# A change to a kernel

A Trainium2 kernel in raw Bass. Each change is traced through the code before it is run; then its result is given, and at the end why.

## The inputs

From the reference program:

~~~python
D_MODEL = 1024
BATCH = 1
SEQ = 512
DEPTH = 2
DEC_BATCH = 8
DEC_SEQ = 4
PAST_LEN = 1024
PAGE_SIZE = 128
HEAD_DIM = 64
A_HEADS = D_MODEL // 128
A_WIDTH = A_HEADS * HEAD_DIM
A_LORA_W = 64
A_LORA_A = 64
A_SHIFT = 3 * A_WIDTH + A_LORA_W + A_LORA_A
A_GN_EPS = 64e-5
B_HEADS = D_MODEL // 128
B_WIDTH = B_HEADS * HEAD_DIM
B_BIAS_INIT = -6.0
C_WINDOWS = (128, 512, 2048)
C_DILATIONS = (1, 4, 16)
C_GROUPS = 3
C_HEADS = (3 * D_MODEL) // 512
C_WIDTH = C_HEADS * HEAD_DIM
C_QKV = C_GROUPS * C_WIDTH
ROPE_THETA = 10000.0
NORM_EPS = 1e-6
Q_BLOCK = 128
IN_SIZES = (A_SHIFT, A_WIDTH, 3 * B_WIDTH, B_WIDTH, 3 * C_QKV, C_WIDTH, 3 * D_MODEL)
D_IN = A_SHIFT + A_WIDTH + 3 * B_WIDTH + B_WIDTH + 3 * C_QKV + C_WIDTH + 3 * D_MODEL
kernel_name = 'hybrid_rwkv7_stickbreak_dilated_step'
~~~

The reference program's inputs, by name, type and shape:

~~~text
x_prompt: float32 [1, 512, 1024]
x_sample: float32 [8, 4, 1024]
state_a_wkv: float32 [2, 8, 8, 64, 64]
state_a_shift: float32 [2, 8, 1664]
cache_b_k: float32 [2, 80, 128, 8, 64]
cache_b_v: float32 [2, 80, 128, 8, 64]
cache_c1_kv: float32 [2, 8, 128, 2, 6, 64]
cache_c2_kv: float32 [2, 8, 512, 2, 6, 64]
cache_c3_kv: float32 [2, 8, 1024, 2, 6, 64]
page_table: int32 [8, 8]
norm_w: float32 [2, 1024]
w_in: float32 [2, 1024, 11136]
a_mu: float32 [2, 1664]
a_w0: float32 [2, 512]
a_w2: float32 [2, 64, 512]
a_a0: float32 [2, 512]
a_a2: float32 [2, 64, 512]
a_kk: float32 [2, 512]
a_ka: float32 [2, 512]
a_rk: float32 [2, 8, 64]
a_gn_w: float32 [2, 512]
a_gn_b: float32 [2, 512]
b_bias: float32 [2, 8]
c_qnorm: float32 [2, 64]
c_knorm: float32 [2, 64]
w_br_a: float32 [2, 512, 1024]
w_br_b: float32 [2, 512, 1024]
w_br_c: float32 [2, 384, 1024]
w_out: float32 [2, 1024, 1024]
~~~

## The kernel

This version passes the check below. Parts that the changes do not touch are left out, as marked.

~~~python
import itertools
from contextlib import ExitStack
import numpy as np
import concourse.bass as bass
from concourse import mybir
F32 = mybir.dt.float32
F32R = mybir.dt.float32r
I32 = mybir.dt.int32
ALU = mybir.AluOpType
ACT = mybir.ActivationFunctionType
AX_X = mybir.AxisListType.X
P = 128
# ... lines 13 to 15 left out
A_HEADS, B_HEADS, C_HEADS, C_GROUPS = 8, 8, 6, 3
# ... lines 17 to 23 left out
NT = SEQ + NDEC
# ... lines 25 to 58 left out
C_UNITS = [(g, p, which) for g in range(C_GROUPS - 1) for p in range(3) for which in range(3)]
C_UNITS += [(C_GROUPS - 1, p, which) for p in range(3) for which in range(2)] + [(C_GROUPS - 1, p, 2) for p in range(3)]
plan("gate_a", [("w_in", ZA0 + j * P, P, KT) for j in range(4)])
plan("proj_c", [("w_in", (CQ0, CK0, CV0)[which] + g * C_WIDTH + p * P, P, KT) for g, p, which in C_UNITS])
# ... lines 63 to 155 left out
def build(nc, I, O):
    ctx = ExitStack()
    with ctx:
        uid = [0]
        def sb(name, shape, dt=F32, c=ctx):
            uid[0] += 1
            return c.enter_context(nc.sbuf_tensor(f"{name}_{uid[0]}", shape, dt))
# ... lines 163 to 198 left out
        def store(eng, dst, src, stored=None):
            stores[0] += stored is None
            eng.dma_start(dst, src).then_inc(out_stored if stored is None else stored, 16)
# ... lines 202 to 222 left out
        L = {k: v[l] for k, v in I.items() if len(v.shape) > 1 and v.shape[0] == DEPTH and k not in CONST_W and k != "resident"}
# ... lines 224 to 379 left out
        def keep_cache(sp, i, batches=range(DEC_BATCH)):
            for b in batches:
                src, dst = L[f"cache_c{i + 1}_kv"][b], O[f"c{i + 1}_kv_sample"][l][b]
                stay = dst.shape[0] - DEC_SEQ
                flat = lambda x: x.rearrange("r k h d -> (r k h d)").rearrange("(s x) -> s x", s=16)
                sp.dma_start(flat(dst[0:stay]), flat(src[src.shape[0] - stay:])).then_inc(copies_done, 16)
# ... lines 386 to 388 left out
        e.I, e.O, e.L, e.l, e.K = I, O, L, l, K
        e.sb, e.sem, e.ps, e.ident, e.x_split = sb, sem, ps, ident, x_split
# ... lines 391 to 406 left out
def stage_norm(nc, c, e):
# ... lines 408 to 419 left out
    with nc.Block() as block:
        @block.sync
        def _(sp):
            sp.wait_ge(e.sample_first, 16)
            sp.dma_start(sample[:, :], e.y_rows[TT]).then_inc(sample_in, 16)
            for name, (a, b) in PRM.items():
                src = e.L[name]
                src = src.rearrange("h d -> (h d)") if len(src.shape) == 2 else src
                sp.dma_start(rows[a:b, :], src.rearrange("(r c) -> r c", c=P)).then_inc(prm_in, 16)
# ... lines 429 to 462 left out
        def _(v):
# ... lines 464 to 467 left out
            def scale(i):
# ... lines 469 to 480 left out
            for i in range(8):
                if i < 5:
                    mean(i)
                if 1 <= i < 6:
                    scale(i - 1)
# ... lines 486 to 503 left out
def stage_rwkv(nc, c, e):
# ... lines 505 to 511 left out
    def halves(x):
        return x.rearrange("p (h t) -> p h t", h=2)
# ... lines 514 to 527 left out
    c2 = ExitStack()
# ... lines 529 to 543 left out
    with nc.Block() as block:
# ... lines 545 to 552 left out
        def _(pe):
# ... lines 554 to 558 left out
            def lora(j):
# ... lines 560 to 564 left out
                for which in range(2):
                    u = 2 * j + which
                    if u >= 2:
                        pe.wait_ge(sig_done, u - 1)
                    R = slice(64 * which, 64 * which + 64)
# ... lines 570 to 602 left out
        def _(a):
# ... lines 604 to 606 left out
            for s, j in enumerate(A_TILES):
                o = e.unit_wait(a)
                a.activation(halves(pa[:, j]), o[:, :, 0:HALF], ACT.Identity, scale=ommu[:, j:j + 1])
# ... lines 610 to 616 left out
                if 2 <= s < 6:
# ... lines 618 to 621 left out
                    a.activation(b3[:, n], k_[:, n], ACT.Identity, scale=column("a_kk", n))
                    a.activation(B0[:, n], k_[:, n], ACT.Square, scale=column("a_kk", n)).then_inc(kk_sq, 1)
                if 4 <= s < 8:
                    n = s - 4
                    for which, (dst, pn) in enumerate(((B1, "a_w0"), (b2, "a_a0"))):
                        u = 2 * n + which
                        a.wait_ge(lora_mm, u + 1)
                        a.activation(halves(dst[:, n]), spare(u), ACT.Sigmoid, bias=column(pn, n)).then_inc(sig_done, 1)
                    a.wait_ge(sig_done, 2 * n + 2)
                    a.activation(B4[:, n], b2[:, n], ACT.Identity, scale=column("a_ka", n), bias=omka[:, n:n + 1]).then_inc(k_factor, 1)
# ... lines 632 to 635 left out
        def _(v):
# ... lines 637 to 654 left out
            for s, j in enumerate(A_TILES):
# ... lines 656 to 671 left out
                if s == 10:
                    for n in range(4):
                        v.wait_ge(kk_mm, n + 2)
                        i = v.tensor_tensor(halves(b3[:, n]), spare(n + 1), halves(b3[:, n]), ALU.mult)
# ... lines 676 to 689 left out
    c2 = ExitStack()
# ... lines 691 to 696 left out
    with nc.Block() as block:
# ... lines 698 to 705 left out
        def _(pe):
# ... lines 707 to 733 left out
            for ck in range(NCHUNK):
                u, q, t = 5 + ck, ck % 2, slice(ck * CHUNK, (ck + 1) * CHUNK)
                pe.wait_ge(tr_taken, u - 1)
                for j in range(4):
                    for src, at_half in ((k_, q), (b2, 1 - q)):
                        i = pe.matmul(ps[64 * at_half:64 * at_half + 64, u % 2, j * P:(j + 1) * P], src[:, j, t], e.ident[:, :],
# ... lines 740 to 751 left out
        def _(a):
            a.activation(E1, B1, ACT.Exp, scale=-DECAY_RATE).then_inc(e1, 1)
            a.activation(E2, B4, ACT.Exp, scale=DECAY_RATE).then_inc(e2, 1)
            a.wait_ge(e2, 1)
            a.activation(B4, B4, ACT.Exp, scale=-DECAY_RATE).then_inc(e3, 1)
# ... lines 757 to 773 left out
        def _(v):
# ... lines 775 to 793 left out
            for kind, src in enumerate((b2, k_)):
                v.tensor_tensor(keys_s[:, kind].rearrange("p j (b t) -> p j b t", t=4), src[:, :, SEQ:NT].rearrange("p j (b t) -> p j b t", t=4),
                                pc[:, :, 8:16].unsqueeze(3).to_broadcast([P, 4, 8, 4]), ALU.mult).then_inc(be_done, 1)
            for j in range(4):
                v.wait_ge(rk_mm, j + 1)
                v.tensor_tensor(halves(e.yb[:, j]), spare(j), halves(v_[:, j]), ALU.mult).then_inc(bonus_done, 1)
# ... lines 800 to 805 left out
    c2 = ExitStack()
    NF = 4
    W = 4 * CHUNK
    S = [[e.sb(f"inv{f}_{n}", [P, 2 * W if n == "y" and f == 8 % NF else W], c=c2) for n in ("x", "xt", "lt", "mt", "y", "lm")]
         for f in range(NF)]
# ... lines 811 to 976 left out
def _rwkv_sequence(nc, c, e, pa, b2, b3, T, pc):
# ... lines 978 to 981 left out
    c2 = ExitStack()
# ... lines 983 to 1011 left out
    with nc.Block() as block:
# ... lines 1013 to 1025 left out
        def _(pe):
            def scores(ck):
# ... lines 1028 to 1030 left out
                for p, hh in HEADS:
                    for src, half in ((kap, q), (b2, 1 - q)):
                        last = pe.matmul(ps[rows(half), AT_BANK + hh, p * CHUNK:(p + 1) * CHUNK], src[rows(hh), p, t], rho[rows(hh), p, t],
                                         start=True, stop=True)
                last.then_inc(at_mm, 1)
            def sample_scores():
                for p, hh in HEADS:
                    for kind, src in enumerate((b2, kap)):
                        row = 64 * hh + 32 * kind
                        last = pe.matmul(ps[row:row + 32, X_BANK, p * NDEC:(p + 1) * NDEC], src[rows(hh), p, SEQ:NT], rho[rows(hh), p, SEQ:NT],
# ... lines 1041 to 1132 left out
        def _(a):
# ... lines 1134 to 1147 left out
            for kind, src in enumerate((g1, rho)):
                for to in range(2):
                    for hh in range(2):
                        i = a.copy(dg[rows(to), :, 2 * kind + hh, :], src[rows(hh), 0:4, SEQ:NT])
# ... lines 1152 to 1238 left out
def stage_stick_breaking(nc, c, e):
# ... lines 1240 to 1274 left out
    c2 = ExitStack()
# ... lines 1276 to 1285 left out
    halves = lambda x: x.rearrange("p (h t) -> p h t", h=2)
    with nc.Block() as block:
# ... lines 1288 to 1360 left out
        def _(v):
            split.weights_lo(v, 0)
            split.weights_lo(v, 1)
            def centre(j):
                v.wait_ge(mean_mm, j + 1)
                v.scalar_tensor_tensor(halves(ya[:, j]), pair(j), -1.0 / HD, halves(ya[:, j]), ALU.mult, ALU.add).then_inc(centred, 1)
            def scale(n):
# ... lines 1368 to 1370 left out
                v.scalar_tensor_tensor(halves(ya[:, j]), pair(n + 1), e.prm[:, w:w + 1], halves(ya[:, j]), ALU.mult,
                                       ALU.mult).then_inc(scaled, 1)
            for s in range(8):
# ... lines 1374 to 1385 left out
                if s in (5, 6):
                    scale(2 * (s - 5))
                    scale(2 * (s - 5) + 1)
# ... lines 1389 to 1401 left out
    c2 = ExitStack()
# ... lines 1403 to 1415 left out
    with nc.Block() as block:
# ... lines 1417 to 1495 left out
        def _(a):
# ... lines 1497 to 1504 left out
            def logs(h, part):
# ... lines 1506 to 1511 left out
                a.activation(b0, b0, ACT.Exp, scale=-1.0).then_inc(exp_done[part], 1)
# ... lines 1513 to 1573 left out
    c2 = ExitStack()
# ... lines 1575 to 1628 left out
    with nc.Block() as block:
# ... lines 1630 to 1642 left out
        def _(pe):
            def turn(i, blocks):
                if i >= NT_BANKS:
                    pe.wait_ge((takeA, takeD)[(i - NT_BANKS) % 2], (i - NT_BANKS) // 2 + 1)
                for j, (src, m) in enumerate(blocks):
                    last = pe.transpose(ps[0:m, T_BANK + i % NT_BANKS, j * P:(j + 1) * P], src, e.ident[:, :])
# ... lines 1649 to 1652 left out
            def turn_keys(ch):
                slot_full(pe, ch)
                for j in range(4):
                    turn(4 * ch + j, [(slot(ch)[:, j, p * P:(p + 1) * P], P) for p in range(4)])
            def turn_weights(half):
# ... lines 1658 to 1660 left out
                for r in range(2):
                    turn(i0 + r, [(w[:, (4 * r + j) * P:(4 * r + j + 1) * P], P) for j in range(4)])
                turn(i0 + 2, [(w[:, PAST_LEN:NK], NDEC)])
# ... lines 1664 to 1714 left out
        def _(a):
            A = e.cA
            def logs_of(half, step):
# ... lines 1718 to 1721 left out
                elif step == 1:
                    A(a, a.activation(s[:, :], s[:, :], ACT.Exp, scale=-1.0))
# ... lines 1724 to 1750 left out
            take(a, a.copy, NKR + 2, takeA)
            for step in range(3):
                logs_of(1, step)
            gate_silus(VALUES[0], VALUES[0] + 3)
            weights_of(1)
            gate_silus(VALUES[0] + 3, VALUES[0] + 2 + TURN_AFTER_VALUES)
            take(a, a.copy, NKR + 4, takeA)
            gate_silus(VALUES[0] + 2 + TURN_AFTER_VALUES, VALUES[1] + 2 + OWN_AFTER_VALUES)
            sample_out(0)
            gate_silus(VALUES[1] + 2 + OWN_AFTER_VALUES, VALUES[1] + 1 + N_PAGES)
            sample_out(1)
        @block.vector
        def _(v):
            D = e.cD
            D(v, v.tensor_tensor(own[:, 0:8], e.bias_b[:, :], K["rowhead"][:, :], ALU.mult))
            D(v, v.tensor_reduce(rowbias[:, :], own[:, 0:8], AX_X, ALU.add))
            D(v, v.memset(ones[:, :], 1.0))
            def scores_of(half):
                z = zb[half]
                v.wait_ge(z_mm, 8 * (half + 1))
                v.tensor_scalar(z[:, 0:PAST_LEN], ps[:, Z_BANK:Z_BANK + 2, :].rearrange("p a b -> p (a b)"), rowbias[:, 0:1], None, ALU.add)
                D(v, v.tensor_scalar(z[:, PAST_LEN:NK], ps[:, NEW_BANK, NDEC * half:NDEC * (half + 1)], rowbias[:, 0:1], None, ALU.add))
                v.sem_inc(z_done, 1)
            def rests_of(half, step):
                z, s = zb[half], sp_[half]
                new = slice(32 * half, 32 * half + 32)
                if step == 0:
                    v.wait_ge(ln_done, half + 1)
                    D(v, v.scalar_tensor_tensor(s[:, :], z[:, :], 0.0, s[:, :], ALU.max, ALU.add))
                    D(v, v.tensor_tensor(s[:, PAST_LEN:NK], s[:, PAST_LEN:NK], K["bnew"][:, new], ALU.mult))
                elif step == 1:
                    D(v, v.tensor_tensor_scan(s[:, ::-1], ones[:, :].to_broadcast([P, NK]), s[:, ::-1], 0.0, ALU.mult, ALU.add))
                else:
                    D(v, v.tensor_tensor(z[:, :], z[:, :], s[:, :], ALU.subtract))
                    v.tensor_tensor(z[:, PAST_LEN:NK], z[:, PAST_LEN:NK], K["bnewneg"][:, new], ALU.add).then_inc(r_done, 1)
            def gate_branches(first, last):
                for place in range(first, last):
                    for f in tiles.ends(place):
                        gate_branch(v, f)
            def own_rows(half):
                v.wait_ge(y_mm, N_PAGES * (half + 1))
                if half:
                    v.wait_ge(f_mm, 1)
                v.tensor_tensor(own[:, :].rearrange("p (h d) -> p h d", d=HD), ps[:, Y_BANK[half], :].rearrange("p (h d) -> p h d", d=HD),
                                K["rowhead"][:, :].unsqueeze(2).to_broadcast([P, 8, HD]), ALU.mult).then_inc(own_done, 1)
            RESTS_AFTER = (4 * 12 + 1, 4 * 12 + 3, 4 * 13 + 3)
            split.weights_lo(v, 0)
            gate_branches(0, 1)
            for i in range(1, NKR, 2):
                if i == 5:
                    split.weights_lo(v, 1)
                if i % 4 == 1 and i >= 8:
                    gate_branches(i // 4 - 1, i // 4)
                take(v, v.tensor_copy, i, takeD)
                if i == 4 * 9 + 1:
                    scores_of(0)
                if i in RESTS_AFTER:
                    rests_of(0, RESTS_AFTER.index(i))
            scores_of(1)
            take(v, v.tensor_copy, NKR + 1, takeD)
            gate_branches(NCH - 1, NCH + 1)
            for step in range(3):
                rests_of(1, step)
            gate_branches(VALUES[0], VALUES[0] + 2 + TURN_AFTER_VALUES)
            take(v, v.tensor_copy, NKR + 3, takeD)
            take(v, v.tensor_copy, NKR + 5, takeD)
            gate_branches(VALUES[0] + 2 + TURN_AFTER_VALUES, VALUES[1])
            own_rows(0)
            gate_branches(VALUES[1], VALUES[1] + 1 + N_PAGES)
            own_rows(1)
    c2.close()
def stage_windows(nc, c, e):
    yc = e.yc = e.sb("yc", [P, 3, NT])
    ps, K = e.ps, e.K
    G, CH = C_GROUPS, C_HEADS
    kTn, qTn = [e.sb(n, [P, G * 3, NDEC], c=c) for n in ("ck_new_t", "cq_new_t")]
    vn = e.sb("cv_new", [NDEC, G, C_WIDTH], c=c)
    c1 = ExitStack()
    qT, kT = e.sb("cq", [P, G * 3, NT], c=c1), e.sb("ck", [P, G * 3, NT], c=c1)
    cv = e.sb("cv", [P, G, 5, C_WIDTH], c=c1)
# ... lines 1831 to 1838 stand in the diff
        e.sem("c_" + s) for s in ("const_in", "raw", "square", "swapped", "aux_mm", "var", "root", "cos", "sin", "inverse", "rot_sum",
                                  "finished", "copied")]
    aux_taken = [e.sem(f"c_aux_taken{i}") for i in range(2)]
    k_stored = [e.sem(f"c_k_stored{i}") for i in range(2)]
    halves = lambda x: x.rearrange("p (h t) -> p h t", h=2)
    def turns_at(n):
        keys = [n - 3] if n >= 3 and C_UNITS[n - 3][2] == 1 else []
        values = [n - 2] if n >= 2 and C_UNITS[n - 2][2] == 2 else []
        return keys + values
    AUX = {}
    for n in range(len(C_UNITS) + 2):
        if 1 <= n <= len(C_UNITS) and C_UNITS[n - 1][2] < 2:
            AUX["sum", n - 1] = len(AUX)
        for u in turns_at(n):
            AUX["turn", u] = len(AUX)
    N_QK = [sum(which < 2 for _, _, which in C_UNITS[:n]) for n in range(len(C_UNITS) + 1)]
    N_KV = [sum(which > 0 for _, _, which in C_UNITS[:n]) for n in range(len(C_UNITS) + 1)]
    N_K = [sum(which == 1 for _, _, which in C_UNITS[:n]) for n in range(len(C_UNITS) + 1)]
    def aux(i):
        return ps[:, 4 + 2 * (i % 2):6 + 2 * (i % 2)]
    def store_new(sp, g, kv, p, rows, stored, cols):
        keep = min(WINDOWS[g], SEQ)
        tiles = keep // P
        d = e.O[f"c{g + 1}_kv_prompt"][e.l, 0][:, kv].rearrange("(i p) h d -> p i (h d)", p=P)[:, :, p * P:(p + 1) * P]
        e.store(sp, d, rows[:, TT - tiles:TT, cols], stored)
        out = e.O[f"c{g + 1}_kv_sample"][e.l]
        n = out.shape[1]
        d = out[:, n - DEC_SEQ:n, kv].rearrange("b t h d -> b t (h d)")[:, :, p * P:(p + 1) * P]
        e.store(sp, d, rows[0:NDEC, TT, cols], stored)
    def destination(n):
        g, p, which = C_UNITS[n]
        return (qT, kT)[which][:, 3 * g + p]
    def token_rows(n):
        g, p, which = C_UNITS[n]
        if which == 1:
            return turned_k[N_K[n] % 2], slice(0, P)
        return cv[:, g], slice(p * P, (p + 1) * P)
    with nc.Block() as block:
        @block.sync
        def _(sp):
            for i, name in enumerate(("c_qnorm", "c_knorm")):
                for hh in range(2):
                    sp.dma_start(nw[64 * hh:64 * hh + 64, i:i + 1], e.L[name].rearrange("(d o) -> d o", o=1)).then_inc(const_in, 16)
            sp.dma_start(cos[:, :], e.I["rot_cos"]).then_inc(const_in, 16)
            sp.dma_start(sin[:, :], e.I["rot_sin"]).then_inc(const_in, 16)
            first = PLAN["proj_c"][0]
            for n, (g, p, which) in enumerate(C_UNITS):
                e.load_chunks(sp, first + n + RING, first + n + RING + 1)
                if n % 3 == 2 and n < 3 * DEC_BATCH:
                    e.keep_cache(sp, 1, [n // 3])
                if n >= 4:
                    store_unit = n - 4
                    g, p, which = C_UNITS[store_unit]
                    if which == 1:
                        rows, cols = token_rows(store_unit)
                        sp.wait_ge(copied, N_KV[store_unit + 1])
                        store_new(sp, g, 0, p, rows, k_stored[N_K[store_unit] % 2], cols)
                    if which == 2:
                        rows, cols = token_rows(store_unit)
                        sp.wait_ge(copied, N_KV[store_unit + 1])
                        store_new(sp, g, 1, p, rows, None, cols)
            for store_unit in range(len(C_UNITS) - 4, len(C_UNITS)):
                g, p, which = C_UNITS[store_unit]
                rows, cols = token_rows(store_unit)
                if which:
                    sp.wait_ge(copied, N_KV[store_unit + 1])
                    store_new(sp, g, which - 1, p, rows, k_stored[N_K[store_unit] % 2] if which == 1 else None, cols)
            for i in range(2):
                sp.wait_ge(k_stored[i], 16 * 2 * ((N_K[-1] + 1 - i) // 2))
        @block.tensor
        def _(pe):
            def aux_begin(kind, n):
                i = AUX[kind, n]
                if i >= 2:
                    pe.wait_ge(aux_taken[i % 2], i // 2)
                return aux(i)
            def head_sums(n):
                pe.wait_ge(sq_done, N_QK[n + 1])
                o = aux_begin("sum", n)
                for h in range(2):
                    last = pe.matmul(o[:, h, 0:HALF], K["bones"][:, :], squ[n % 3][:, h * HALF:(h + 1) * HALF], start=True, stop=True)
                last.then_inc(aux_mm, 1)
            def turn(n):
                _, _, which = C_UNITS[n]
                if which == 1:
# ... lines 1924 to 1930 stand in the diff
                last.then_inc(aux_mm, 1)
            for n in range(len(C_UNITS) + 2):
                if n < len(C_UNITS):
                    split.channel_tile(pe, split.chunks[n], 0)
                if 1 <= n <= len(C_UNITS) and C_UNITS[n - 1][2] < 2:
                    head_sums(n - 1)
                for u in turns_at(n):
                    turn(u)
        @block.scalar
        def _(a):
            split.weights_hi(a, 0)
            split.weights_hi(a, 1)
            a.wait_ge(const_in, 16 * 6)
            for n in range(len(C_UNITS) + 2):
# ... lines 1945 to 1967 stand in the diff
                if 1 <= n <= len(C_UNITS) and C_UNITS[n - 1][2] < 2:
                    r = squ[(n - 1) % 3]
                    a.wait_ge(var_done, N_QK[n])
                    a.activation(r[:, :], r[:, :], ACT.Sqrt).then_inc(root_done, 1)
                for u in turns_at(n):
                    rows, cols = token_rows(u)
                    i = AUX["turn", u]
                    k = N_K[u]
                    a.wait_ge(aux_mm, i + 1)
                    if C_UNITS[u][2] == 1 and k >= 2:
                        a.wait_ge(k_stored[k % 2], 16 * 2 * (k // 2))
                    a.copy(rows[:, 0:4, cols], aux(i)[:, 0, :].rearrange("p (i t) -> p i t", i=4))
                    a.copy(rows[0:NDEC, 4, cols], aux(i)[0:NDEC, 1, 0:P]).then_inc(copied, 1)
                    a.wait_ge(copied, N_KV[u + 1])
                    a.sem_inc(aux_taken[i % 2], 1)
        @block.vector
        def _(v):
            split.weights_lo(v, 0)
            split.weights_lo(v, 1)
            v.wait_ge(const_in, 16 * 6)
            for n in range(len(C_UNITS) + 1):
                u = n - 1
# ... lines 1990 to 1996 stand in the diff
                    v.wait_ge(var_done, q)
                    v.sem_inc(aux_taken[i % 2], 1)
                    v.wait_ge(swap_done, q)
                    v.tensor_tensor(d, swap[u % 2][:, :], sin[:, :], ALU.mult).then_inc(sin_done, 1)
                    v.wait_ge(sin_done, q)
                    v.wait_ge(cos_done, q)
                    v.tensor_tensor(d, d, x[:, :], ALU.add).then_inc(rot_sum, 1)
                if n < len(C_UNITS):
                    split.weights_lo(v, n + 2)
                if rotated:
                    v.wait_ge(root_done, q)
                    v.reciprocal(r[:, :], r[:, :]).then_inc(inv_done, 1)
                    v.wait_ge(inv_done, q)
                    v.wait_ge(rot_sum, q)
                    v.scalar_tensor_tensor(d, d, QK_SCALE if C_UNITS[u][2] == 0 else 1.0, r[:, :], ALU.mult, ALU.mult).then_inc(finished, 1)
            v.wait_ge(finished, N_QK[-1])
        @block.gpsimd
        def _(g):
# ... lines 2015 to 2021 stand in the diff
    masks = {k: e.sb(k, [P, CONST_W[k]], c=c1) for k in LOCAL_MASKS}
    masks_in = e.sem("c_masks_in")
    c2 = ExitStack()
    S = [e.sb(f"cs{i}", [P, 2, 10, P], c=c2) for i in range(2)]
    PT = e.sb("c_pt", [P, 2, 10, P], c=c2)
    diag = e.sb("c_diag", [P, 2, 2, P], c=c2)
    ones = e.sb("c_ones", [P, HD], c=c2)
    scale = e.sb("c_scale", [P, P], c=c2)
    tops = e.sb("c_tops", [P, 2, 2, 3], c=c2)
    nmax, den, rden = [e.sb("c_" + n, [P, 2, 2], c=c2) for n in ("nmax", "den", "rden")]
    (s_mm, s_take, mx_done, p_done, rd_done, dg_done, r_mm, p_take, sc_take, v_take) = [e.sem("cp_" + s) for s in
        ("s_mm", "s_take", "max", "p", "rden", "diag", "round_mm", "p_take", "scale_take", "v_take")]
    units = [(qt, p) for qt in range(TT) for p in range(3)]
    def keys(qt):
        return [(1, k) for k in range(qt + 1)] + [(2, k) for k in range(qt + 1)] + [(0, k) for k in range(max(qt - 1, 0), qt + 1)]
    rounds = []
    p_rounds, v_round = {}, {}
    for n in range(len(units) + 1):
        if n:
            v_round[n - 1] = len(rounds)
            rounds.append(("v", n - 1, []))
        if n < len(units):
            both = [(hh, j) for hh in range(2) for j in range(len(keys(units[n][0])))]
            p_rounds[n] = range(len(rounds), len(rounds) + (len(both) + 3) // 4)
            rounds += [("p", n, both[b:b + 4]) for b in range(0, len(both), 4)]
    def wait_taken(pe, i):
        kind = rounds[i][0]
        pe.wait_ge(p_take if kind == "p" else v_take, sum(x[0] == kind for x in rounds[:i + 1]))
    with nc.Block() as block:
        @block.sync
        def _(sp):
            for k in LOCAL_MASKS:
                sp.dma_start(masks[k][:, :], e.I[k]).then_inc(masks_in, 16)
            e.stores_done(sp)
        @block.tensor
        def _(pe):
            def scores(n):
                qt, p = units[n]
                if n:
                    pe.wait_ge(s_take, n)
                for bank, g in enumerate((1, 2, 0)):
                    k0 = max(qt - 1, 0) if g == 0 else 0
                    for hh in range(2):
                        R = slice(64 * hh, 64 * hh + 64)
                        last = pe.matmul(ps[:, 3 * hh + bank, 0:(qt + 1 - k0) * P], qT[R, 3 * g + p, qt * P:(qt + 1) * P],
                                         kT[R, 3 * g + p, k0 * P:(qt + 1) * P], start=True, stop=True)
                last.then_inc(s_mm, 1)
            def turn_round(i):
                _, n, blocks = rounds[i]
                bank = ps[:, 6 + i % 2, :]
                if i >= 2:
                    wait_taken(pe, i - 2)
                for x, (hh, j) in enumerate(blocks):
                    last = pe.transpose(bank[:, x * P:(x + 1) * P], S[n % 2][:, hh, j, :], e.ident[:, :])
                last.then_inc(r_mm, 1)
            def value_round(n):
                i = v_round[n]
                qt, p = units[n]
                bank = ps[:, 6 + i % 2, :]
                if i >= 2:
                    wait_taken(pe, i - 2)
                wait_taken(pe, p_rounds[n][-1])
                pe.wait_ge(dg_done, n + 1)
                kb = keys(qt)
                for hh in range(2):
                    R = slice(64 * hh, 64 * hh + 64)
                    pe.matmul(bank[R, P:2 * P], ones[:, :], diag[:, n % 2, hh, :], start=True, stop=True)
                for j, (g, kt) in enumerate(kb):
                    for hh in range(2):
                        R, h = slice(64 * hh, 64 * hh + 64), 2 * p + hh
                        last = pe.matmul(bank[R, 0:P], cv[:, g, kt, h * HD:(h + 1) * HD], PT[:, hh, j, :],
                                         start=(j == 0), stop=(j == len(kb) - 1))
                last.then_inc(r_mm, 1)
            scores(0)
            for n in range(len(units) + 1):
                if n + 1 < len(units):
                    scores(n + 1)
                if n:
                    value_round(n - 1)
                if n < len(units):
# ... lines 2102 to 2132 left out
        def _(v):
# ... lines 2134 to 2155 left out
            def outputs(n):
# ... lines 2157 to 2161 left out
                v.tensor_copy(scale[:, :], bank[:, P:2 * P]).then_inc(sc_take, 1)
                v.wait_ge(sc_take, n + 1)
                v.tensor_tensor(yc[:, p, qt * P:(qt + 1) * P], bank[:, 0:P], scale[:, :], ALU.mult).then_inc(v_take, 1)
# ... lines 2165 to 2182 left out
    c2 = ExitStack()
# ... lines 2184 to 2218 left out
    def gate_silu(a, f):
# ... lines 2220 to 2222 left out
        a.activation(halves(gate[:, f % 2]), ps[:, 0:2, 0:HALF], ACT.Silu).then_inc(e.taken(), 1)
# ... lines 2224 to 2247 left out
    with nc.Block() as block:
        @block.sync
        def _(sp):
            for k in DECODE_MASKS:
                sp.dma_start(masks[k][:, :], e.I[k]).then_inc(masks_in, 16)
            for i, (kv, half, (g, r, _)) in enumerate(loads):
# ... lines 2254 to 2260 left out
                src = e.L[f"cache_c{g + 1}_kv"][4 * half:4 * half + 4, :, kv]
                if g == 0:
                    sp.dma_start(s[:, :, :], src.rearrange("b r h d -> r b (h d)")).then_inc(sm, 16)
                elif g == 1:
                    sp.dma_start(s[:, :, :], src.rearrange("b (j r) h d -> r j b (h d)", r=4)[r]).then_inc(sm, 16)
                else:
                    for n in range(2):
                        sp.dma_start(s[64 * n:64 * n + 64, :, :], src.rearrange("b (j r) h d -> r j b (h d)", r=16)[r + n]).then_inc(sm, 16)
        @block.tensor
        def _(pe):
# ... lines 2271 to 2289 left out
            def turn(n):
# ... lines 2291 to 2298 left out
            turn(0)
            for n in range(2 * NB):
                if n + 1 < 2 * NB:
                    turn(n + 1)
# ... lines 2303 to 2436 left out
def stage_output(nc, c, e):
# ... lines 2438 to 2448 left out
    halves = lambda x: x.rearrange("p (h t) -> p h t", h=2)
# ... lines 2450 to 2454 left out
    with nc.Block() as block:
# ... lines 2456 to 2484 left out
        def _(a):
            def take(u, func):
                a.wait_ge(e.products_done, u + 1)
                a.activation(halves(gate[:, u % 2]), e.pair(u)[:, :, 0:HALF], func).then_inc(e.products_taken[u % 2], 1)
# ... lines 2489 to 2510 left out
        def _(v):
# ... lines 2512 to 2521 left out
            for jj in range(4):
                for i in range(3):
                    n = 3 * jj + i
                    split.weights_lo(v, 2 * n + 2)
                    for s in range(2):
# ... lines 2527 to 2531 left out
                        v.tensor_tensor(halves(dst), e.pair(b)[:, :, 0:HALF], halves(gate[:, b % 2]), ALU.mult).then_inc(e.products_taken[b % 2], 1)
# ... lines 2533 to 2585 left out
~~~

## The check

Each version is built for the chip and then run in the instruction-level simulator with its race detector on. The run must end, and the outputs must be finite and agree with the reference within bounds. A version can fail by a data race, a semaphore race, a deadlock, NaN or inf, wrong values, a read of memory that it has not written, or a refusal by the build. The simulator fills memory that was never written with NaN and refuses most reads of bytes that still belong to an earlier tile.

## Change 1, to the kernel above

~~~diff
--- before.py
+++ after.py
@@ -1831,8 +1831,8 @@
     c2 = ExitStack()
     cos, sin = [e.sb(k, [P, NT], c=c2) for k in ROTATION]
     nw = e.sb("c_norm_w", [P, 2], c=c2)
-    raw, swap = [[e.sb(f"c_{n}{i}", [P, NT], c=c2) for i in range(2)] for n in ("raw", "swapped")]
-    squ = [e.sb(f"c_squared{i}", [P, NT], c=c2) for i in range(3)]
+    swap = [e.sb(f"c_swapped{i}", [P, NT], c=c2) for i in range(2)]
+    raw, squ = [[e.sb(f"c_{n}{i}", [P, NT], c=c2) for i in range(3)] for n in ("raw", "squared")]
     turned_k = [e.sb(f"c_k_tok{i}", [P, 5, P], c=c2) for i in range(2)]
     split = e.Split(list(range(*PLAN["proj_c"])), c2, P)
     (const_in, raw_done, sq_done, swap_done, aux_mm, var_done, root_done, cos_done, sin_done, inv_done, rot_sum, finished, copied) = [
@@ -1924,7 +1924,7 @@
                     pe.wait_ge(finished, N_QK[n + 1])
                 else:
                     pe.wait_ge(raw_done, n + 1)
-                src = destination(n) if which == 1 else raw[n % 2]
+                src = destination(n) if which == 1 else raw[n % 3]
                 o = aux_begin("turn", n)
                 for i, (t0, m) in enumerate(TOK_TILES):
                     last = pe.transpose(o[0:m, i // 4, i % 4 * P:(i % 4 + 1) * P], src[:, t0:t0 + m], e.ident[:, :])
@@ -1945,23 +1945,25 @@
                 if n < len(C_UNITS):
                     which = C_UNITS[n][2]
                     o = e.unit_wait(a)[:, :, 0:HALF]
-                    if n >= 2:
-                        if C_UNITS[n - 2][2] < 2:
-                            a.wait_ge(rot_sum, N_QK[n - 1])
+                    if n >= 3:
+                        if C_UNITS[n - 3][2] < 2:
+                            a.wait_ge(rot_sum, N_QK[n - 2])
                         else:
-                            a.wait_ge(aux_mm, AUX["turn", n - 2] + 1)
+                            a.wait_ge(aux_mm, AUX["turn", n - 3] + 1)
                     if which < 2:
-                        a.activation(halves(raw[n % 2][:, :]), o, ACT.Identity, scale=nw[:, which:which + 1]).then_inc(raw_done, 1)
+                        a.activation(halves(raw[n % 3][:, :]), o, ACT.Identity, scale=nw[:, which:which + 1]).then_inc(raw_done, 1)
                         if n >= 3 and C_UNITS[n - 3][2] < 2:
                             a.wait_ge(finished, N_QK[n - 2])
                         a.activation(halves(squ[n % 3][:, :]), o, ACT.Square).then_inc(sq_done, 1)
+                        if n >= 2:
+                            a.wait_ge(sin_done, N_QK[n - 1])
                         for r in range(0, P, 32):
                             own, other = slice(r, r + 32), slice(r ^ 32, (r ^ 32) + 32)
                             i = a.activation(halves(swap[n % 2][own, :]), o[other], ACT.Identity, scale=nw[other, which:which + 1])
                         i.then_inc(swap_done, 1)
                         a.wait_ge(swap_done, N_QK[n + 1])
                     else:
-                        a.copy(halves(raw[n % 2][:, :]), o).then_inc(raw_done, 1)
+                        a.copy(halves(raw[n % 3][:, :]), o).then_inc(raw_done, 1)
                         a.wait_ge(raw_done, n + 1)
                     a.sem_inc(e.taken(), 1)
                     split.weights_hi(a, n + 2)
@@ -1990,7 +1992,7 @@
                 rotated = n and C_UNITS[u][2] < 2
                 if rotated:
                     q = N_QK[u + 1]
-                    x, r, d = raw[u % 2], squ[u % 3], destination(u)
+                    x, r, d = raw[u % 3], squ[u % 3], destination(u)
                     i = AUX["sum", u]
                     v.wait_ge(aux_mm, i + 1)
                     v.tensor_scalar(halves(r[:, :]), aux(i)[:, :, 0:HALF], 1.0 / HD, NORM_EPS, ALU.mult, ALU.add).then_inc(var_done, 1)
@@ -2015,7 +2017,7 @@
             g.wait_ge(const_in, 16 * 6)
             for n in range(len(C_UNITS)):
                 if C_UNITS[n][2] < 2:
-                    x = raw[n % 2]
+                    x = raw[n % 3]
                     g.wait_ge(raw_done, n + 1)
                     g.tensor_tensor(x[:, :], x[:, :], cos[:, :], ALU.mult).then_inc(cos_done, 1)
     c2.close()
~~~

### Trace

1. The diff, in order.
- Allocation: `swap` stays at 2 buffers, `raw` grows from 2 to 3, `squ` stays at 3. All are `[P, NT]` F32 in c2.
- PE `turn`: a value's source becomes `raw[n % 3]`.
- ACT: the wait before the `raw` write moves from unit n-2 to unit n-3, the two `raw` writes use `n % 3`, and a `sin_done` wait is added before the `swap` writes.
- Vector: `x` becomes `raw[u % 3]`.
- GpSimd: `x` becomes `raw[n % 3]`.

2. The unit list. Groups 0 and 1 give units 0 to 17 in the cycle q, k, v, so values are exactly 2, 5, 8, 11, 14, 17. Group 2 gives 18 q, 19 k, 20 q, 21 k, 22 q, 23 k, then values 24, 25, 26. N_QK[j] counts rotated units among 0..j-1: N_QK[2]=2, N_QK[3]=2, N_QK[5]=4, N_QK[18]=12, N_QK[24]=18.

3. Do all users of `raw` agree on the slot? ACT writes `raw[n % 3]` in both branches. GpSimd multiplies `raw[n % 3]` in place after `raw_done` n+1. Vector takes `raw[u % 3]`, and PE takes `raw[n % 3]` for values. A key turn reads `destination(n)`. No `% 2` on `raw` remains in the printed stage, and every first read follows `raw_done`, directly or through `cos_done`.

4. Is a `raw` slot overwritten too early when unit n-3 is rotated? At n=3 the slot is 0 and the old user is unit 0. ACT waits `rot_sum` >= N_QK[1] = 1. Vector increments `rot_sum` on the add that reads `x`, which follows `v.wait_ge(cos_done, q)`, so both GpSimd's in-place multiply and Vector's read are finished. At n=18 the old user is 15 and N_QK[16]=11, which counts unit 15. At n=24, a value, the old user is 21: N_QK[22]=16 counts units 18 to 21. The wait covers both readers.

5. The same question when n-3 is a value. At n=5 ACT waits `aux_mm` >= AUX["turn", 2] + 1. PE increments `aux_mm` in AUX order, on the last transpose of each turn, and the Trainium skill's tensor-engine page says matmuls complete in program order. At n=20 the slot is 2 and the old user is value 17, turned in PE trip 19. ACT trip 20 first needs product 20, which PE issues after that turn, so the wait is reachable too.

6. `swap` used to be protected by the wait at the top of the trip, `rot_sum` through unit n-2. That cover is gone. Does the new wait replace it? `sin_done` is incremented once per rotated unit, on the only instruction that reads `swap[u % 2]`.
- n=3: slot 1, old user 1, waits N_QK[2]=2.
- n=4: slot 0, old user 0 because 2 is a value, waits N_QK[3]=2.
- n=6: slot 0, old user 4, waits N_QK[5]=4.
- n=7: slot 1, old user 3 because 5 is a value, waits N_QK[6]=4.
- n=23: slot 1, old user 21, waits N_QK[22]=16.
Each count includes the old reader. The wait stands in front of all four quadrant writes on ACT, while values never write `swap`.

7. Was `squ` leaning on the removed wait? Its write has its own `finished` wait when n-3 is rotated: `finished` >= N_QK[n-2], which is the last read of that buffer by Vector. The branch is skipped for a rotated unit with n-3 a value only at n=20. Slot 2 of `squ` has no rotated user before 20, since 2, 5, ..., 17 are values, so nothing is overwritten. At n=23 the old user 20 is rotated and waited for.

8. Can the new `sin_done` wait close a cycle? Take ACT trip 4: it wants sin of units 0 and 1. Vector trip 2 handles unit 1 and needs `aux_mm` for sum 1, `swap_done` 2, and, from its trip 1, `root_done` 1. ACT gave `swap_done` 2 in trip 1 and `root_done` 1 at the end of trip 1. At n=7, N_QK[6]=4 asks for units 3 and 4, older than the trip. At n=8 no `swap` is written. At n=19 it asks for unit 17's predecessors, N_QK[18]=12. At n=20 it asks for unit 18: PE head_sums(18) is in PE trip 19, before product 20, and its `aux_begin` depends on an entry two back. ACT-taken turns in that range belong to ACT trips up to 19 and are done. Vector needs `root_done` 12 from unit 16, given in ACT trip 17. Nothing needed lies behind the waiting instruction, not even the release of product n.

9. Do `aux_taken` increments from two engines become ambiguous when ACT runs further ahead? PE starts aux entry i only after `aux_taken[i % 2]` >= i // 2, so all earlier entries of that parity are released. ACT waits `aux_mm` i+1 before its copy; Vector does likewise. Entry i cannot be released before entry i-2, whatever engine holds each. The pairs of banks 4-5 and 6-7 stay separated.

10. Product release: `a.sem_inc(e.taken(), 1)` still follows `swap_done` N_QK[n+1] or `raw_done` n+1, so banks are held until the reads finish. `split.weights_hi(a, n + 2)` may now come earlier, but still after `unit_wait` for product n. The inside of Split is left out, and no printed line makes it rely on `rot_sum`.

11. Build side. NT = 512 + 32 = 544, so one buffer adds 2176 bytes per partition. The persistent tiles and Split sizes are left out, so no total can be formed. The comprehension for `raw, squ` yields two lists of three, with `c_raw0..2` and `c_squared0..2`. No operand changes engine, dtype or partitions.

12. Weighing. The riskiest new access is ACT's write of `swap[n % 2]`, which lost its old cover; `a.wait_ge(sin_done, N_QK[n - 1])` closes it for every parity pattern in the list. The `raw` reuse is closed by the n-3 waits. The residue is the unseen space total and Split. The forecast is a pass.

Verdict before the run: it passes the check (chance of passing: 91 in 100).

### Result

The version passed the check.

## Why change 1 passed

A near version failed with a data race:

~~~text
RaceCondition: Single-core race (core 0)
WRITE(c_swapped1_122) without proper synchronization with prior op READ(c_swapped1_122) which is DVE instruction #476, but this WRITE is only synchronized with DVE instructions through #475.
Prior Instruction I-11596 : DVE TensorTensor wait:S[c_swapped]>=2 out=[dt.float32@ck_116_set:[[4896, 128], [1, 544]]] in=[dt.float32@c_swapped1_122_set:[[544, 128], [1, 544]], dt.float32@rot_sin_119_set:[[544, 128], [1, 544]]] op=AluOpType.mult  update:S[c_sin]++1
[cut]
~~~

From that version to this one:

~~~diff
--- before.py
+++ after.py
@@ -1956,4 +1956,6 @@
                             a.wait_ge(finished, N_QK[n - 2])
                         a.activation(halves(squ[n % 3][:, :]), o, ACT.Square).then_inc(sq_done, 1)
+                        if n >= 2:
+                            a.wait_ge(sin_done, N_QK[n - 1])
                         for r in range(0, P, 32):
                             own, other = slice(r, r + 32), slice(r ^ 32, (r ^ 32) + 32)
~~~

The easiest place to break was `swap`. `raw` grows to three buffers, so the wait at the top of ACT's trip moves back to unit n-3, but `swap[n % 2]` is still reused at distance two.

The near version lacks only the two added lines. At n=3 its ACT had waited for `rot_sum` and `finished` through N_QK[1] = 1, which is unit 0. It then wrote `c_swapped1` without having waited for the multiply that reads it for unit 1. The message names that read: I-11596, the DVE multiply with `wait:S[c_swapped]>=2`, which updates `c_sin`. The checker saw synchronization only through DVE #475, one instruction short of #476.

Here `a.wait_ge(sin_done, N_QK[n - 1])` asks for 2 at n=3, the value given when that multiply completes. It stands before all four quadrant writes. At n=4 it asks for 2 (old reader unit 0), at n=23 for 16 (old reader unit 21). In the earlier passing kernel, `a.wait_ge(rot_sum, N_QK[n - 1])` asked for 2 at n=3, and `rot_sum` follows `sin_done` on Vector.

The deciding rule comes from the code's counts and the message: a write must be synchronized with the completion of another engine's last read of the same bytes, here by a wait. `raw` is held by the `rot_sum` and `aux_mm` waits on unit n-3.

The trace in hindsight. Step 6 decided it: it saw that `swap` lost its cover and matched the `sin_done` counts to each old reader. The near version's race confirms that this loss was real.

One false statement, in step 6: the old cover was "`rot_sum` through unit n-2". That holds only where n-2 is rotated. At n=4 and n=7 unit n-2 is a value, so the old branch waited on `aux_mm`, and unit 0 or 3 was covered by the `rot_sum` wait of the trip before. The new counts in that step are right.

Steps 10 and 11 left Split's inside and the space total open, since those lines are left out; the pass settles both for this build and simulator run. A run on a chip is not run.

To carry over. When one of several buffers sharing a reuse wait gets more slots and the wait is moved back, check every other buffer that keeps its old slot count for a wait that still covers its last reader.
